# A change to a kernel

A Trainium2 kernel in Tile. Each change is traced through the code before it is run; then its result is given, and at the end why.

## The inputs

From the reference program:

~~~python
D_MODEL = 1024
BATCH = 1
SEQ = 512
DEPTH = 1
N_Q_HEADS = 16
N_KV_HEADS = 2
HEAD_DIM = 64
Q_PER_KV = N_Q_HEADS // N_KV_HEADS
WINDOW = 128
BLOCK = 128
ROPE_THETA = 500000.0
ROPE_DIM = HEAD_DIM // 4
ATTN_W = N_Q_HEADS * HEAD_DIM
KV_W = N_KV_HEADS * HEAD_DIM
CONV_CH = D_MODEL
CONV_WIDTH = 31
D_FF = 2816
PLE_DIM = 256
EPS = 1e-6
NEG_INF = -1e30
SPLIT_SIZES = (ATTN_W, KV_W, KV_W, 2 * CONV_CH, 2 * D_MODEL)
D_IN = sum(SPLIT_SIZES)
CHUNK = 64
MIX_WIDTH = D_MODEL
POOL_WIDTH = MIX_WIDTH // 2
POOL_WINDOWS = (2, 4, 8, 16)
POOL_GROUPS = len(POOL_WINDOWS)
POOL_GROUP_DIM = POOL_WIDTH // POOL_GROUPS
DN_WIDTH = MIX_WIDTH - POOL_WIDTH
DN_HEADS = 4
DN_HEAD_DIM = DN_WIDTH // DN_HEADS
CONV_K = 4
IN_COLS = POOL_WIDTH + 4 * DN_WIDTH + 2 * DN_HEADS
MEM_LEN = 256
XA_HEADS = 4
XA_HEAD_DIM = D_MODEL // XA_HEADS
D_FF_2 = 4 * D_MODEL
_drawn_inputs = setup_inputs
def setup_inputs(seed=0):
    out = dict(first_inputs(seed))
    for name, value in second_inputs(seed + 1).items():
        if name != "x":
            out[name + "_2"] = value
    return out
def setup_inputs(seed=0):
    import zlib
    import numpy as np
    out = dict(_drawn_inputs(seed))
    spreads = {}
    factors = {'q_norm': 8.0,
     'k_norm': 8.0,
     'sinks': 8.0,
     'dw_b': 4.417,
     'conv_ln_g': 2.899,
     'conv_ln_b': 8.0,
     'ffn2_norm': 2.922,
     'ple_gate_norm': 5.893,
     'a_log_2': 3.201,
     'dt_bias_2': 8.0,
     'dn_out_norm_g_2': 4.824,
     'norm_xattn_g_2': 8.0,
     'mem_norm_g_2': 8.0,
     'norm_mlp_g_2': 7.014}
    for name, (base, spread) in spreads.items():
        noise = np.random.default_rng([zlib.crc32(name.encode()), seed]).standard_normal(out[name].shape)
        drawn = base * np.exp(spread * noise) if base else spread * noise
        out[name] = __import__('jax').numpy.asarray(drawn.astype(out[name].dtype))
    for name, factor in factors.items():
        out[name] = (out[name] * factor).astype(out[name].dtype)
    return out
~~~

## The kernel

This version passes the check below. Parts that the changes do not touch are left out, as marked.

~~~python
import math
from contextlib import ExitStack
import numpy as np
import concourse.bass as bass
import concourse.tile as tile
from concourse import mybir
F32 = mybir.dt.float32
F32R = mybir.dt.float32r
AF = mybir.ActivationFunctionType
ALU = mybir.AluOpType
AX = mybir.AxisListType
P = 128
S = 512
D = 1024
ND = D // P
EPS = 1e-6
NEG = -1e30
VEC_COLS = [
    ("ffn1_norm", 8), ("mix_norm", 8), ("ffn2_norm", 8), ("ple_norm", 8), ("ple_gate_norm", 8),
    ("q_norm", 1), ("q_norm_r", 1), ("k_norm", 1), ("sinks", 16), ("dw_w", 31 * 8), ("dw_b", 8),
    ("conv_ln_g", 8), ("conv_ln_b", 8),
    ("norm_mix_g_2", 8), ("pool_scale_2", 4), ("conv_w_2", 48), ("a_log_2", 16), ("dt_bias_2", 16),
# ... lines 23 to 29 left out
NVEC = _o
CST_COLS = [
# ... lines 32 to 38 left out
NCST = _o
MIX_ORDER = [0, 1]
# ... lines 41 to 43 left out
XA_ORDER = [("w_xk_2", m) for m in range(3)]
for _h in range(4):
    for _m in (2 * _h, 2 * _h + 1):
        XA_ORDER.append(("w_xq_2", _m))
        if 3 + _m < 8:
            XA_ORDER.append(("w_xk_2", 3 + _m))
    XA_ORDER += [("w_xv_2", 2 * _h), ("w_xv_2", 2 * _h + 1)]
def unit_plan():
    plan = []
    def add(name, ids, nb=8):
        for i in ids:
            plan.append((name, i, nb))
    def ffn(tag):
        for lo, hi in ((0, 8), (8, 16), (16, 22)):
            for j in range(lo, hi):
                add(tag + "_wgu", [j, 22 + j])
            add(tag + "_wdown" + str(lo // 8), range(8), hi - lo)
    ffn("ffn1")
    add("w_in", [8, 9])
    for c in range(8):
# ... lines 64 to 68 left out
    add("w_out", range(8))
    ffn("ffn2")
    add("ple_proj", range(8), 2)
    add("ple_gate_w", range(8))
# ... lines 73 to 86 left out
class Kern:
    def __init__(self, ctx, tc, a, out, plan):
        self.tc, self.nc, self.a, self.out = tc, tc.nc, a, out
        nc = self.nc
        pool = lambda n, **k: ctx.enter_context(tc.tile_pool(name=n, **k))
        self.pc = pool("cst", bufs=1)
        self.pb = pool("big", bufs=1)
        self.pt = pool("tmp", bufs=1)
        self.pw = pool("wts", bufs=1)
        self.dr = pool("dram", bufs=1, space=bass.MemoryType.DRAM)
        self.ps = pool("psum", bufs=1, space=bass.MemoryType.PSUM)
        self.n = 0
        self.plan, self.pos = plan, 0
        self.staged, self.split_ = {}, {}
        self.bg = []
    def nm(self, s):
        self.n += 1
        return f"{s}_{self.n}"
    def big(self, s, dt=F32):
        return self.pb.tile([P, 8, S], dt, tag="b16", name=self.nm(s), bufs=5)
    def c5(self, s, bufs=10):
        return self.pm.tile([P, 542], F32, tag="c5", name=self.nm(s), bufs=bufs)
    def t2(self, s, dt=F32, cols=S, tag="t2", bufs=6):
        pool = self.pm if tag == "qs" else self.pt
        return pool.tile([P, cols], dt, tag=tag, name=self.nm(s), bufs=bufs)
    def mm(self):
        return self.ps.tile([P, S], F32, tag="mm", name=self.nm("mm"), bufs=self.MM)
    def pbig(self):
        return self.pq.tile([P, 2 * S], F32, tag="pbig", name=self.nm("pbig"), bufs=2)
    def pd(self):
        return self.pq.tile([P, S], F32, tag="pd", name=self.nm("pd"), bufs=4)
    def phase(self, name):
        ctx = ExitStack()
        self.pm = ctx.enter_context(self.tc.tile_pool(name=name, bufs=1))
        self.pq = ctx.enter_context(self.tc.tile_pool(name=name + "_ps", bufs=1, space=bass.MemoryType.PSUM))
        return ctx
    def sm(self):
        return self.ps.tile([P, S], F32, tag="sm", name=self.nm("sm"), bufs=4 - self.MM)
    def vcol(self, name, i=0, n=1):
        o = VOFF[name] + i
        return self.vec[:, o:o + n]
    def ccol(self, name, lo=0, n=None):
        o = COFF[name] + lo
        n = n if n is not None else dict(CST_COLS)[name]
        return self.cst[:, o:o + n]
    AHEAD_DMA, AHEAD_SPLIT, BOOST, MM = 4, 2, 400, 3
    def w_dma(self, i, parts=1):
        if i >= len(self.plan) or i in self.staged:
            return
        name, idx, nb = self.plan[i]
        st = self.pw.tile([P, nb * P], F32, tag="wst", name=self.nm("wst"), bufs=2)
        self.staged[i] = st
        n = nb * P // parts
        for p in range(parts):
            self.nc.sync.dma_start(st[:, p * n:p * n + n], self.a[name][idx][:, p * n:p * n + n])
    def w_split(self, i, parts=1):
        if i >= len(self.plan) or i in self.split_:
            return
        self.w_dma(i)
        nb = self.plan[i][2]
        st = self.staged[i]
        h = self.pw.tile([P, nb * P], F32R, tag="wh", name=self.nm("wh"), bufs=3)
        l = self.pw.tile([P, nb * P], F32R, tag="wl", name=self.nm("wl"), bufs=3)
        self.split_[i] = (h, l)
        n = nb * P // parts
        for p in range(parts):
            c = slice(p * n, p * n + n)
            self.nc.scalar.copy(h[:, c], st[:, c])
            self.nc.vector.tensor_tensor(out=l[:, c], in0=st[:, c], in1=h[:, c].bitcast(F32), op=ALU.subtract)
    def w_prefetch(self, n=None):
        for i in range(self.pos, self.pos + (n or self.AHEAD_SPLIT)):
            self.w_split(i)
        for i in range(self.pos, self.pos + self.AHEAD_DMA):
            self.w_dma(i)
    def w_get(self, name, idx):
        assert self.plan[self.pos][:2] == (name, idx), (self.plan[self.pos], name, idx)
        i = self.pos
        self.w_split(i)
        self.pos += 1
        self.staged.pop(i)
        return self.split_.pop(i)
    def tick(self):
        live = []
        for g in self.bg:
            try:
                next(g)
                live.append(g)
            except StopIteration:
                pass
        self.bg = live
    def drain(self):
        while self.bg:
            self.tick()
    def mark(self, label):
        pass
    def mm3(self, ps, h, l, xh, xl, first, last):
        mm = self.nc.tensor.matmul
        self.last_mm = mm(ps, h, xh, start=first, stop=False)
        mm(ps, h, xl, start=False, stop=False)
        mm(ps, l, xh, start=False, stop=last)
    def unit(self, name, idx, xs, evac, N=S, fill=0, mid=None):
        self.mark(f"{name}/{idx}")
        wh, wl = self.w_get(name, idx)
        ps = self.mm()
        nb = len(xs)
        for k, (xh, xl) in enumerate(xs):
            sl = slice(k * P, k * P + P)
            self.mm3(ps[:, :N], wh[:, sl], wl[:, sl], xh, xl, k == 0, k == nb - 1)
            if k == 0 and fill:
                self.take(fill, self.last_mm)
            if k == nb // 2 and mid:
                mid()
        with self.tc.high_priority(offset=self.BOOST):
            self.w_prefetch()
            evac(ps)
        self.tick()
    def group(self, entries, xs, part, drain=False, fill=0):
        begun = []
        for i, (name, m, evac) in enumerate(entries):
            self.mark(f"{name}/{m}")
            wh, wl = self.w_get(name, m)
            ps = self.mm()
            begun.append((wh, wl, ps, evac))
            for k in range(part):
                sl = slice(k * P, k * P + P)
                self.mm3(ps[:], wh[:, sl], wl[:, sl], *xs[k], k == 0, False)
                if k == 0 and fill:
                    self.take(fill, self.last_mm)
            with self.tc.high_priority(offset=self.BOOST):
                self.w_prefetch(max(1, min(self.AHEAD_SPLIT, 2 - i)))
            if drain:
                self.tick()
        if drain:
            self.drain()
        for wh, wl, ps, evac in begun:
            for k in range(part, len(xs)):
                sl = slice(k * P, k * P + P)
                self.mm3(ps[:], wh[:, sl], wl[:, sl], *xs[k], False, k == len(xs) - 1)
            with self.tc.high_priority(offset=self.BOOST):
                self.w_prefetch()
                evac(ps)
            if not drain:
                self.tick()
    def units(self, name, n, xs, first, part, evac, fill=0):
        if first:
            self.group([(name, m, lambda ps, m=m: evac(m, ps)) for m in range(first)], xs, part, True, fill)
        for m in range(first, n):
            self.unit(name, m, xs, lambda ps: evac(m, ps), fill=fill)
    def boost(self, n):
        return self.tc.high_priority(offset=n)
    def split(self, h, l, src, col=None):
        nc = self.nc
        if col is None:
            nc.scalar.copy(h, src)
            nc.vector.tensor_tensor(out=l, in0=src, in1=h.bitcast(F32), op=ALU.subtract)
        else:
            nc.scalar.activation(h, src, AF.Copy, scale=col)
            nc.vector.scalar_tensor_tensor(out=l, in0=src, scalar=col, in1=h.bitcast(F32),
                                           op0=ALU.mult, op1=ALU.subtract)
    def rsqrt(self, ps, n, out, N=S, after=None):
        nc = self.nc
        lnv, r0, v = self.t2("lnv")[:, :N], self.t2("r0")[:, :N], self.t2("rv")[:, :N]
        ln = nc.scalar.activation(lnv, ps, AF.Ln, scale=1.0 / n, bias=self.ccol("eps"))
        if after is not None:
            self.preload("natural_log_exp_and_others", after, ln)
        nc.vector.tensor_scalar(out=v, in0=ps, scalar1=1.0 / n, scalar2=EPS, op0=ALU.mult, op1=ALU.add)
        nc.scalar.activation(r0, lnv, AF.Exp, scale=-0.5)
        nc.scalar.square(lnv, r0)
        nc.vector.scalar_tensor_tensor(out=v, in0=v, scalar=-0.5, in1=lnv, op0=ALU.mult, op1=ALU.mult)
        nc.vector.scalar_tensor_tensor(out=out, in0=v, scalar=1.5, in1=r0, op0=ALU.add, op1=ALU.mult)
    def small(self, s, n=16):
        return self.pm.tile([P, n], F32, tag=s, name=self.nm(s))
    def rsqrt_small(self, v, out, tag, after=None):
        nc = self.nc
        n = v.shape[-1]
        lnv, r0 = (self.small(tag + k, n) for k in ("ln", "r0"))
        ln = nc.scalar.activation(lnv[:], v, AF.Ln)
        if after is not None:
            self.preload("natural_log_exp_and_others", after, ln)
        nc.scalar.activation(r0[:], lnv[:], AF.Exp, scale=-0.5)
        nc.vector.tensor_tensor(out=lnv[:], in0=r0[:], in1=r0[:], op=ALU.mult)
        nc.vector.scalar_tensor_tensor(out=lnv[:], in0=v, scalar=-0.5, in1=lnv[:], op0=ALU.mult, op1=ALU.mult)
        nc.vector.scalar_tensor_tensor(out=out, in0=lnv[:], scalar=1.5, in1=r0[:], op0=ALU.add, op1=ALU.mult)
    def preload(self, table, after, before):
        ld = self.nc.scalar.preload_act_table_set(table)
        self.order(ld, after)
        self.order(before, ld)
    def order(self, later, earlier):
        self.tc.add_manual_dep(
            later.ins, earlier.ins.name,
            mybir.DependencyInfo(mybir.DependencyClass.NoSync, mybir.DependencyReason.DATA),
            reason="order")
    def feed(self, acc, x, last, N=S):
        nc = self.nc
        if not acc:
            pool = self.pt if acc is self.acc else self.pm
            acc.append(pool.tile([P, S], F32, tag="ss", name=self.nm("ss"))[:, :N])
            self.last_sq = nc.scalar.square(acc[0], x)
            return
        sq = self.t2("sq")[:, :N]
        self.last_sq = nc.scalar.square(sq, x)
        nc.vector.tensor_tensor(out=acc[0], in0=acc[0], in1=sq, op=ALU.add)
    def norm_R(self, acc, n=D, N=S, ps=None, after=None):
        R = self.t2("R", tag="R", bufs=2)
        ps = ps or self.sm()
        self.nc.tensor.matmul(ps[:, :N], self.ccol("ones"), acc[0], start=True, stop=True)
        self.rsqrt(ps[:, :N], n, R[:, :N], N, after=after or self.last_sq)
        return R
    def norm_chunk(self, m, gname, last):
        x = self.x[:, m, :]
        self.feed(self.acc, x, last)
        if gname is not None:
            self.split(self.xh[:, m, :], self.xl[:, m, :], x, self.vcol(gname, m))
    def new_xhl(self, operand=True):
        if operand:
            self.xh, self.xl = self.big("xh", F32R), self.big("xl", F32R)
        self.acc = []
    def xs(self):
        return [(self.xh[:, k, :], self.xl[:, k, :]) for k in range(ND)]
    def resid(self, m, ps, scale, gname, last_pass):
        x = self.x[:, m, :]
        self.nc.vector.scalar_tensor_tensor(out=x, in0=ps[:], scalar=scale, in1=x, op0=ALU.mult, op1=ALU.add)
        if last_pass:
            if m == 0:
                self.new_xhl(gname is not None)
            self.norm_chunk(m, gname, m == ND - 1)
    def lazy_R(self, acc, **k):
        st = []
        def get():
            if not st:
                st.append(self.norm_R(acc, **k))
            return st[0]
        return get
    def scaled(self, ps, R, tag="t2", bufs=6, N=S):
        t = self.t2("z", tag=tag, bufs=bufs)
        self.nc.vector.tensor_tensor(out=t[:, :N], in0=ps[:, :N], in1=R[:, :N], op=ALU.mult)
        return t
    def load(self, g0):
        nc = self.nc
        self.cst = self.pc.tile([P, NCST], F32, tag="cst", name="cst")
        self.vec = self.pc.tile([P, NVEC], F32, tag="vec", name="vec")
        self.x = self.big("x")
        nc.scalar.dma_start(self.vec[:], self.a["vec"])
        nc.sync.dma_start(self.x[:, 0, :], self.a["xT"][:, 0, :])
        self.w_dma(0, 4)
        for k in range(1, ND):
            nc.sync.dma_start(self.x[:, k, :], self.a["xT"][:, k, :])
        self.w_dma(1)
        nc.sync.dma_start(self.cst[:], self.a["cst"])
        self.new_xhl()
        self.w_split(0, 4)
        for k in range(ND):
            self.split(self.xh[:, k, :], self.xl[:, k, :], self.x[:, k, :], self.vcol(g0, k))
        self.w_split(1)
        for k in range(ND):
            self.feed(self.acc, self.x[:, k, :], k == ND - 1)
    def ffn(self, tag, gnext):
        nc = self.nc
        getR = self.lazy_R(self.acc)
        xs = self.xs()
        for lo, hi in ((0, 8), (8, 16), (16, 22)):
            n = hi - lo
            hh, hl = self.big("hh", F32R), self.big("hl", F32R)
            for j in range(n):
                s = self.t2("s")
                def ev_g(ps):
                    R = getR()
                    t = self.t2("t")
                    nc.vector.tensor_tensor(out=t[:], in0=ps[:], in1=R[:], op=ALU.mult)
                    nc.scalar.activation(s[:], t[:], AF.Silu)
                def ev_u(ps):
                    R = getR()
                    t = self.t2("t")
                    nc.vector.tensor_tensor(out=t[:], in0=ps[:], in1=R[:], op=ALU.mult)
                    nc.vector.tensor_tensor(out=s[:], in0=s[:], in1=t[:], op=ALU.mult)
                    self.split(hh[:, j, :], hl[:, j, :], s[:])
                late = []
                first = lo + j == 0
                self.unit(tag + "_wgu", lo + j, xs, late.append if first else ev_g)
                self.unit(tag + "_wgu", 22 + lo + j, xs, lambda ps: ([ev_g(p) for p in late], ev_u(ps)))
            hs = [(hh[:, k, :], hl[:, k, :]) for k in range(n)]
            for m in range(ND):
                self.unit(f"{tag}_wdown{lo // 8}", m, hs,
                          lambda ps: self.resid(m, ps, 0.5, gnext, hi == 22))
    def spill_x(self):
        self.xd = self.dr.tile([P, 8, S], F32, tag="xd", name="xd")
        for k in range(ND):
            self.nc.sync.dma_start(self.xd[:, k, :], self.x[:, k, :])
    def reload_x(self):
        self.x = self.big("x")
        for k in range(ND):
            self.nc.sync.dma_start(self.x[:, k, :], self.xd[:, k, :])
    def qk_chain(self, src, gname, done):
        nc = self.nc
        sq = self.t2("sq")
        nc.scalar.square(sq[:], src[:])
        yield
        ps = self.pd()
        nc.tensor.matmul(ps[:], self.ccol("bd64"), sq[:], start=True, stop=True)
        r = self.t2("qr")
        self.rsqrt(ps[:], 64, r[:])
        nc.vector.scalar_tensor_tensor(out=src[:], in0=src[:], scalar=self.vcol(gname), in1=r[:],
                                       op0=ALU.mult, op1=ALU.mult)
        sh = self.t2("sh")
        nc.vector.stream_shuffle(sh[:], src[:], [(i ^ 8) if i < 16 else i for i in range(32)])
        nc.gpsimd.tensor_tensor(out=src[:], in0=src[:], in1=self.ccol("ropec"), op=ALU.mult)
        nc.gpsimd.tensor_tensor(out=sh[:], in0=sh[:], in1=self.ccol("ropes"), op=ALU.mult)
        yield
        nc.vector.tensor_tensor(out=src[:], in0=src[:], in1=sh[:], op=ALU.add)
        yield from done(src)
    def rope_tables(self, a):
        nc = self.nc
        self.rcg, self.rsg = a[:, 0, :], a[:, 1, :]
        nc.gpsimd.tensor_scalar(out=self.rcg, in0=self.ccol("ropec"), scalar1=self.vcol("q_norm"),
                                scalar2=None, op0=ALU.mult)
        nc.gpsimd.tensor_scalar(out=self.rsg, in0=self.ccol("ropes"), scalar1=self.vcol("q_norm_r"),
                                scalar2=None, op0=ALU.mult)
    def q_chain(self, c, ps):
        nc = self.nc
        tt = nc.vector.tensor_tensor
        src, sh = self.t2("qf", tag="qs", bufs=4), self.t2("sh")
        nc.scalar.copy(src[:], ps[:])
        nc.vector.stream_shuffle(sh[:], src[:], [(i ^ 8) if i < 16 else i for i in range(32)])
        rot = self.t2("rot")
        tt(out=rot[:], in0=src[:], in1=self.rcg, op=ALU.mult)
# ... lines 412 to 415 left out
        ps = self.pd()
        sq = self.t2("sq")
        for n in range(4):
            blk = slice(n * P, n * P + P)
            nc.tensor.transpose(ps[:, blk], src[:, blk], self.ccol("ident"))
        self.last_sq = nc.scalar.square(sq[:], ps[:])
        sums = self.q2[:, 16 * (c // 2):16 * (c // 2) + 16].rearrange("p (n h) -> p n h", n=4)
        nc.vector.tensor_reduce(sums[:, :, 2 * (c % 2):2 * (c % 2) + 2],
# ... lines 424 to 426 left out
    def q_scales(self, grp):
        nc = self.nc
        v, r = self.small("qv"), self.small(f"qsc{grp}")
        nc.vector.tensor_scalar(out=v[:], in0=self.q2[:, 16 * grp:16 * grp + 16], scalar1=1.0 / 64, scalar2=EPS,
                                op0=ALU.mult, op1=ALU.add)
        self.rsqrt_small(v[:], r[:], "q", self.last_sq)
        nc.vector.tensor_scalar(out=r[:], in0=r[:], scalar1=0.125, scalar2=None, op0=ALU.mult)
        self.q_r[grp] = r
    def k_done(self, kf):
        nc = self.nc
        ks = self.t2("ks")
        nc.sync.dma_start(ks[0:64, :], kf[64:128, :])
        nc.sync.dma_start(ks[64:128, :], kf[0:64, :])
        for g in range(2):
            for par in range(2):
                h, l = self.kph[:, g, par, :], self.kpl[:, g, par, :]
                self.split(h, l, (kf if g == par else ks)[:], self.ccol("half", par, 1))
            yield
    def v_chain(self, vT):
        nc = self.nc
        nc.gpsimd.memset(self.vpad[:], 0.0)
        yield
        ps = self.pd()
        for b in range(4):
            nc.tensor.transpose(ps[:, b * P:(b + 1) * P], vT[:, b * P:(b + 1) * P], self.ccol("ident"))
        psv = ps[:].rearrange("p (b g d) -> p b g d", b=4, g=2)
        for g in range(2):
            for par in range(2):
                nc.scalar.copy(self.vpad[:, :, g, par, par * 64:par * 64 + 64], psv[:, :, g, :])
    def attn_a(self, grp, b):
        nc = self.nc
        g = grp // 2
        k0 = max(b - 1, 0) * P
        mask = self.ccol("amask", 0 if b == 0 else 256, 256)
        s = self.pm.tile([P, 4, 256], F32, tag="s", name=self.nm("s"), bufs=2)
        st = self.pm.tile([P, 20], F32, tag="st", name=self.nm("st"), bufs=3)
        mx, nm, sm, es, rc = (st[:, 4 * i:4 * i + 4] for i in range(5))
        for hf in range(2):
            ps = self.pd()
# ... lines 466 to 486 left out
        for j in range(4):
            if j < self.NORM_ACT:
                nc.scalar.activation(s[:, j, :], s[:, j, :], AF.Copy, scale=rc[:, j:j + 1])
            else:
                nc.vector.tensor_scalar(out=s[:, j, :], in0=s[:, j, :], scalar1=rc[:, j:j + 1],
                                        scalar2=None, op0=ALU.mult)
        return s
    NORM_ACT = 2
    def attn_b(self, s):
        nc = self.nc
        pt = self.pm.tile([P, 2, 2, 2, P], F32, tag="pt", name=self.nm("pt"), bufs=1)
        for kb in range(2):
            ps = self.pd()
            for j in range(4):
                nc.tensor.transpose(ps[:, j * P:j * P + P], s[:, j, kb * P:kb * P + P], self.ccol("ident"))
            nc.scalar.copy(pt[:, kb].rearrange("p b c d -> p (b c d)"), ps[:])
        return pt
    def attn_c(self, grp, b, pt):
# ... lines 505 to 507 left out
        ps = self.sm()
# ... lines 509 to 517 left out
    def attention(self):
        steps = [(grp, b) for grp in range(4) for b in range(4)]
        live = []
        while steps or live:
            for e in live:
                e[0] += 1
# ... lines 524 to 527 left out
            live = [e for e in live if e[0] < 3]
            if steps and steps[0][0] in self.q_r:
                live.append([0, steps[0], self.attn_a(*steps.pop(0))])
            yield
    def conv_taps(self, c):
        nc = self.nc
        u, y = self.u.pop(c), self.c5("y")[:, :S]
        w = lambda j: self.vcol("dw_w", c * 31 + j, 1)
        pool = c in self.POOL_CONV
        eng = nc.gpsimd if pool else nc.vector
        yield eng.tensor_scalar(out=y, in0=u[:, 30:542], scalar1=w(30), scalar2=self.vcol("dw_b", c),
                                op0=ALU.mult, op1=ALU.add)
        for j in range(30):
            if pool:
# ... lines 542 to 544 left out
                yield r
            else:
                yield eng.scalar_tensor_tensor(out=y, in0=u[:, j:j + S], scalar=w(j), in1=y,
                                               op0=ALU.mult, op1=ALU.add)
        self.y[c] = y
        if len(self.y) == 2:
            self.s1 = self.t2("s1", tag="qs", bufs=4)
            first = next(k for k in self.y if k != c)
            self.nc.gpsimd.tensor_tensor(out=self.s1[:], in0=self.y[first], in1=y, op=ALU.add)
        elif len(self.y) > 2:
            self.nc.gpsimd.tensor_tensor(out=self.s1[:], in0=self.s1[:], in1=y, op=ALU.add)
    def conv_fill(self, chunks):
        for c in chunks:
            while c not in self.u:
                yield None
            yield from self.conv_taps(c)
    def take(self, counts, dep):
        for fill, n in zip(self.fill, counts):
            for _ in range(n):
                r = next(fill, None)
                if r is None:
                    break
                if dep is not None:
                    self.order(r, dep)
    def layer_norm(self):
        nc = self.nc
        ps = self.pd()
# ... lines 572 to 575 left out
        for c in range(ND):
            y = self.y[c]
            nc.vector.tensor_tensor(out=y, in0=y, in1=mu[:], op=ALU.subtract)
            if c == 0:
                nc.scalar.square(ss[:], y)
            else:
                sq = self.t2("sq")
                last = nc.scalar.square(sq[:], y)
                nc.vector.tensor_tensor(out=ss[:], in0=ss[:], in1=sq[:], op=ALU.add)
        for _ in range(self.LN_WAIT):
            yield
        ps = self.pd()
        nc.tensor.matmul(ps[:], self.ccol("ones"), ss[:], start=True, stop=True)
        R = self.t2("Rl", tag="R", bufs=2)
        self.rsqrt(ps[:], D, R[:], after=last)
        self.ch, self.cl = self.big("ch", F32R), self.big("cl", F32R)
        for c in range(ND):
# ... lines 593 to 597 left out
    def normed(self, gname, R):
        nc = self.nc
        h, l = self.big("xnh", F32R), self.big("xnl", F32R)
        for k in range(ND):
            t = self.t2("xn")
            nc.vector.scalar_tensor_tensor(out=t[:], in0=self.x[:, k, :], scalar=self.vcol(gname, k), in1=R[:],
                                           op0=ALU.mult, op1=ALU.mult)
            self.split(h[:, k, :], l[:, k, :], t[:])
        return [(h[:, k, :], l[:, k, :]) for k in range(ND)]
    def mix(self, gnext):
        nc = self.nc
        ctx = self.phase("mixp")
        self.spill_x()
        getR = self.lazy_R(self.acc)
        xs = self.xs()
        self.kph = self.pm.tile([P, 2, 2, S], F32R, tag="kph", name="kph")
        self.kpl = self.pm.tile([P, 2, 2, S], F32R, tag="kpl", name="kpl")
        self.vpad = self.pm.tile([P, 4, 2, 2, P], F32, tag="vpad", name="vpad")
# ... lines 616 to 625 left out
        self.fill = [self.conv_fill([c for c in range(ND) if (c in self.POOL_CONV) == p]) for p in (False, True)]
        F = self.FILL
        for c in range(ND):
            t = self.t2("tcb", tag="qs", bufs=4)
            def ev_cb(ps):
                z = ps if c else self.scaled(ps, getR())
                nc.scalar.activation(t[:], z[:], AF.Tanh, scale=0.5)
            def ev_ca(ps):
                z = ps if c else self.scaled(ps, getR())
                u = self.u[c] = self.c5("u")
                nc.vector.memset(u[:, :30], 0.0)
                nc.vector.scalar_tensor_tensor(out=u[:, 30:542], in0=t[:], scalar=1.0, in1=z[:],
                                               op0=ALU.add, op1=ALU.mult)
# ... lines 639 to 645 left out
        tgd = self.dr.tile([P, 8, S], F32, tag="tgd", name="tgd")
        for i in MIX_ORDER:
            def ev_gb(ps):
                t = self.t2("gb")
                nc.scalar.activation(t[:], ps[:], AF.Tanh, scale=0.5)
                nc.sync.dma_start(tgd[:, i - 34, :], t[:])
# ... lines 652 to 662 left out
        def ev_a(m, ps):
            nc.vector.scalar_tensor_tensor(out=a[:, m, :], in0=a[:, m, :], scalar=1.0, in1=ps[:],
                                           op0=ALU.add, op1=ALU.mult)
# ... lines 666 to 669 left out
        def ev_c(m):
            def ev(ps):
                tg = self.t2("tg", tag="qs", bufs=4)
                nc.sync.dma_start(tg[:], tgd[:, m, :])
                nc.vector.scalar_tensor_tensor(out=tg[:], in0=tg[:], scalar=1.0, in1=ps[:],
                                               op0=ALU.add, op1=ALU.mult)
                nc.vector.tensor_tensor(out=tg[:], in0=tg[:], in1=a[:, m, :], op=ALU.add)
                self.split(mh[:, m, :], ml[:, m, :], tg[:])
            return ev
# ... lines 679 to 685 left out
    LN_WAIT = 6
    LN_AT, POOL_CONV, FILL = 6, (0, 3, 6), ((5, 3), (0, 2), (6, 1), (7, 0), (5, 0))
    def ple(self, gnext):
        nc = self.nc
        ctx = self.phase("plep")
        pr = self.pm.tile([P, 2, S], F32, tag="pr", name="pr")
        ph = self.pm.tile([P, 2, S], F32R, tag="ph", name="ph")
        pl = self.pm.tile([P, 2, S], F32R, tag="pl", name="pl")
# ... lines 694 to 696 left out
        es, acc, getR = [], [], self.lazy_R(self.acc)
        for m in range(ND):
            def ev(ps):
                e = self.c5("e", 8)[:, :S]
                (nc.vector.tensor_copy if m > 4 else nc.scalar.copy)(e, ps[:])
                self.feed(acc, e, m == ND - 1)
                es.append(e)
            self.unit("ple_proj", m, [(ph[:, k, :], pl[:, k, :]) for k in range(2)], ev)
        getE, xs = self.lazy_R(acc, ps=self.pd()), self.xs()
        for m in range(ND):
            def ev2(ps):
                RE, R = getE(), getR()
# ... lines 709 to 721 left out
    def bc(self, col, n):
        return col.rearrange("p (a c) -> p a c", c=1).to_broadcast([P, n, P])
    def msk(self, name):
        return self.ccol(name).rearrange("p (a c) -> p a c", a=1).to_broadcast([P, 4, P])
    def dn(self, s):
        return self.pm.tile([P, 4, P], F32, tag=s, name=self.nm(s), bufs=4)
# ... lines 728 to 732 left out
        ps = self.sm()
# ... lines 734 to 761 left out
        ps = self.sm()
# ... lines 763 to 770 left out
    def conv4(self, raw, ch, out):
        nc = self.nc
        w = lambda j: self.vcol("conv_w_2", ch * 4 + j, 1)
        nc.scalar.activation(out, raw[:, 3:515], AF.Copy, scale=w(3))
        for j in range(3):
            nc.vector.scalar_tensor_tensor(out=out, in0=raw[:, j:j + S], scalar=w(j), in1=out,
                                           op0=ALU.mult, op1=ALU.add)
    def token_squares(self, chunk, j):
        nc = self.nc
        yield
        ps = self.pd()
        sq = self.t2("sq")
        for n in range(4):
            blk = slice(n * P, n * P + P)
            nc.tensor.transpose(ps[:, blk], chunk[:, blk], self.ccol("ident"))
        for n in range(4):
            blk = slice(n * P, n * P + P)
            self.last_sq = nc.scalar.activation(
                sq[:, blk], ps[:, blk], AF.Square, accum_out=self.qk2[:, j + 4 * n:j + 4 * n + 1])
    def dn_scales(self):
        tt = self.nc.vector.tensor_tensor
        v, r = (self.pm.tile([P, 32], F32, tag=t, name=t) for t in ("qkv", "qkr"))
# ... lines 793 to 802 left out
    def dn_chunk(self, n, st):
        nc = self.nc
        tt = nc.vector.tensor_tensor
        mm, tr = nc.tensor.matmul, nc.tensor.transpose
# ... lines 807 to 821 left out
        ps = self.pd()
# ... lines 823 to 827 left out
        ps = self.pd()
# ... lines 829 to 834 left out
        T = self.pm.tile([P, 4, P // 2], F32, tag="T", name=self.nm("T"), bufs=4)
        ps = self.pd()
# ... lines 837 to 841 left out
        ps = self.pd()
# ... lines 843 to 850 left out
        H = P // 2
        def halves(t, l, odd):
            w = 1 << l
            return t.rearrange("p (b two w) -> p b two w", two=2, w=w)[:, :, odd, :]
        def packed(t, l):
            return t.rearrange("p (b w) -> p b w", w=1 << l)
        def a1_evac(ps, l):
            for h in range(4):
                stt(out=halves(A1[:, h, :], l, 0), in0=packed(ps[:, h * H:h * H + H], l), scalar=col(self.g_br, h),
                    in1=halves(lvl(l), l, 0), op0=ALU.mult, op1=ALU.mult)
        ps = self.pd()
# ... lines 862 to 869 left out
        ps = self.pd()
# ... lines 871 to 875 left out
        def keys():
            ps = self.pd()
            for h in range(4):
                tr(ps[:, hs(h)], kT(h), ident)
            st["kd"], st["w"] = self.dn("kd"), self.kq[:, 0:4, blk]
            for h in range(4):
                nc.scalar.activation(st["w"][:, h, :], ps[:, hs(h)], AF.Copy, scale=col(self.g_bg, h))
            for h in range(4):
                nc.scalar.activation(st["kd"][:, h, :], ps[:, hs(h)], AF.Copy, scale=col(self.g_kd, h))
        def values():
            ps = self.pd()
            for h in range(4):
                tr(ps[:, hs(h)], self.vz[:, h, blk], ident)
            st["u"] = self.vz[:, 0:4, blk]
            for h in range(4):
                nc.scalar.activation(st["u"][:, h, :], ps[:, hs(h)], AF.Copy, scale=col(self.g_beta, h))
# ... lines 892 to 913 left out
        ps = self.pd()
# ... lines 915 to 917 left out
        ps = self.pd()
# ... lines 919 to 923 left out
    def dn_scan(self, sts):
        nc = self.nc
        mm = nc.tensor.matmul
        r3 = lambda t: t.rearrange("p (h c) -> p h c", h=4)
        hs = lambda h: slice(h * P, h * P + P)
        St = self.pm.tile([P, 4, P], F32, tag="St", name="St")
# ... lines 930 to 959 left out
    def dn_out(self, n, po):
# ... lines 961 to 964 left out
        sc = self.pm.tile([P, 12], F32, tag="osc", name=self.nm("osc"), bufs=2)
# ... lines 966 to 978 left out
        ps = self.pd()
# ... lines 980 to 985 left out
    def pool_chunk(self, g, raw):
# ... lines 987 to 996 left out
        ct = self.pm.tile([P, 16], F32, tag="pct", name=self.nm("pct"))
# ... lines 998 to 1003 left out
        ps = self.pd()
        nc.tensor.matmul(ps[:], self.wpool[:, g * P:g * P + P], t[:], start=True, stop=True)
        self.split(self.yp[:, g, :], self.yp[:, 4 + g, :], ps[:], self.vcol("pool_scale_2", g))
    def mix2(self, gnext):
        nc = self.nc
        ctx = self.phase("mix2p")
        self.spill_x()
        getR = self.lazy_R(self.acc)
        xs = self.xs()
        self.lvl = self.pm.tile([P, 7 * P], F32, tag="lvl", name="lvl")
# ... lines 1014 to 1018 left out
        def raw(ps, pad):
            t = self.c5("raw", 4)
            nc.gpsimd.memset(t[:, :pad], 0.0)
            nc.vector.tensor_tensor(out=t[:, pad:pad + S], in0=ps[:], in1=getR()[:], op=ALU.mult)
            return t
        self.yp = self.big("yp", F32R)
        def ev_u(g):
            return lambda ps: self.bg.append(self.pool_chunk(g, raw(ps, 16)))
        self.group([("w_in_2", 20, lambda ps: self.bg.append(self.gates(self.scaled(ps, getR())))),
# ... lines 1028 to 1031 left out
            def ev_z(ps):
                z = self.vz[:, 4 + h, :]
                nc.vector.tensor_tensor(out=z, in0=ps[:], in1=getR()[:], op=ALU.mult)
                nc.scalar.activation(z, z, AF.Silu)
                nc.vector.tensor_scalar(out=z, in0=z, scalar1=self.vcol("dn_out_norm_g_2"), scalar2=None,
                                        op0=ALU.mult)
# ... lines 1038 to 1041 left out
        def staggered():
            self.dn_scales()
            live = []
            while chunks or live:
                if chunks:
                    live.append(chunks.pop(0))
                live = [g for g in live if self.alive(g)]
                yield
        for base, ch0, dst, off in ((8, 4, self.kq, 0), (4, 0, self.kq, 4), (12, 8, self.vz, 0)):
            for h in range(4):
                def ev(ps):
                    c = dst[:, off + h, :]
                    self.conv4(raw(ps, 3), ch0 + h, c)
                    nc.scalar.activation(c, c, AF.Silu)
                    if dst is self.kq:
                        self.bg.append(self.token_squares(c, h + 4 * off))
                self.unit("w_in_2", base + h, xs, ev)
            if off == 4:
                self.bg.append(staggered())
        self.yd = self.big("yd", F32R)
        self.bg.append(self.dn_scan(sts))
        self.reload_x()
        ys = [(self.yp[:, k, :], self.yp[:, 4 + k, :]) for k in range(4)]
        for m in range(ND):
            while len(self.ready) < 2:
                self.tick()
            self.unit("w_out_20", m, ys, lambda ps: self.resid(m, ps, 1.0, None, False))
        self.drain()
        ys = [(self.yd[:, k, :], self.yd[:, 4 + k, :]) for k in range(4)]
        self.bg.append(self.mem_prep())
        for m in range(ND):
            self.unit("w_out_21", m, ys, lambda ps: self.resid(m, ps, 1.0, gnext, True))
        ctx.close()
    def alive(self, g):
        try:
            next(g)
            return True
        except StopIteration:
            return False
    def xhead(self, h):
        nc = self.nc
        qh, ql = (t[:, 2 * h:2 * h + 2, :] for t in (self.oh, self.ol))
        s = self.pm.tile([P, 4, 256], F32, tag="xs", name=self.nm("xs"), bufs=2)
        for hf in range(2):
# ... lines 1086 to 1092 left out
            st = self.pm.tile([P, 6], F32, tag="xst", name=self.nm("xst"), bufs=4)
            nm, sm, rc = (st[:, 2 * i:2 * i + 2] for i in range(3))
            p2 = ps[:].rearrange("p (a c) -> p a c", a=2)
            nc.vector.tensor_reduce(nm, p2, axis=AX.X, op=ALU.max, negate=True)
# ... lines 1097 to 1106 left out
        pth = self.pm.tile([P, 2, S], F32R, tag="pth", name=self.nm("pth"), bufs=1)
        ptl = self.pm.tile([P, 2, S], F32R, tag="ptl", name=self.nm("ptl"), bufs=1)
# ... lines 1109 to 1121 left out
    def mem_prep(self):
        nc = self.nc
        M = 256
        mem = self.big("mem", F32R)[:].rearrange("p c (h t) -> p h c t", h=2)
        macc, raw = self.pm.tile([P, M], F32, tag="msum", name="msum"), []
        for i in range(4):
            raw.append(self.c5("memr", 4)[:, :S].rearrange("p (k t) -> p k t", k=2))
            nc.sync.dma_start(raw[i], self.a["memT"][:, 2 * i:2 * i + 2, :])
        for k in range(ND):
            with self.tc.high_priority(offset=self.BOOST):
                src = raw[k // 2][:, k % 2, :]
                sq = self.pm.tile([P, M], F32, tag="msq", name=self.nm("msq"))[:]
                nc.gpsimd.tensor_tensor(out=macc[:] if k == 0 else sq, in0=src, in1=src, op=ALU.mult)
                if k:
                    nc.gpsimd.tensor_tensor(out=macc[:], in0=macc[:], in1=sq, op=ALU.add)
# ... lines 1137 to 1140 left out
        for _ in range(0):
            yield
        self.mem = ops, self.norm_R([macc[:]], N=M, after=self.last_sq)
    last_mm = None
    mem = None
    def xa(self, gnext):
        nc = self.nc
        ctx = self.phase("xap")
        xacc, xs = self.acc, self.xs()
        self.spill_x()
        M = 256
        if self.mem is None:
            self.bg.append(self.mem_prep())
            self.drain()
        ms, RM = self.mem
        self.xk = self.pm.tile([P, 2, 8, M], F32R, tag="xk", name="xk")
        self.xv = self.pm.tile([P, 2, 2, D], F32R, tag="xv", name="xv")
        def v_tr(m, t):
            yield
            ps = self.pd()
            for mb in range(2):
                nc.tensor.transpose(ps[:, mb * P:mb * P + P], t[:, mb * P:mb * P + P], self.ccol("ident"))
            self.split(self.xv[:, 0, :, m * P:m * P + P], self.xv[:, 1, :, m * P:m * P + P],
                       ps[:, :M].rearrange("p (a c) -> p a c", a=2))
        getR = self.lazy_R(xacc)
        self.oh, self.ol = self.big("oh", F32R), self.big("ol", F32R)
        for name, m in XA_ORDER:
            def ev_k(ps):
                t = self.scaled(ps, RM, N=M)
                self.split(self.xk[:, 0, m, :], self.xk[:, 1, m, :], t[:, :M])
            def ev_q(ps):
                t = self.scaled(ps, getR())
                self.split(self.oh[:, m, :], self.ol[:, m, :], t[:])
            def ev_v(ps):
                self.bg.append(v_tr(m, self.scaled(ps, RM, N=M)))
            if name == "w_xq_2":
                self.unit(name, m, xs, ev_q)
            else:
                self.unit(name, m, ms, ev_k if name == "w_xk_2" else ev_v, N=M)
            if name == "w_xv_2" and m % 2 == 0:
                self.bg.append(self.xhead(m // 2))
        self.reload_x()
        os_ = [(self.oh[:, k, :], self.ol[:, k, :]) for k in range(ND)]
        self.units("w_xo_2", ND, os_, self.FIRST_XO, 6,
                   lambda m, ps: self.resid(m, ps, 1.0, gnext, True))
        ctx.close()
    FIRST_XO = 3
    def mlp(self):
        nc = self.nc
        getR = self.lazy_R(self.acc)
        xs = self.xs()
        for s in range(4):
            hh, hl = self.big("hh", F32R), self.big("hl", F32R)
            for j in range(8):
                def ev(ps):
                    t = self.t2("t")
                    nc.vector.scalar_tensor_tensor(out=t[:], in0=ps[:], scalar=0.0, in1=getR()[:],
                                                   op0=ALU.max, op1=ALU.mult)
                    nc.scalar.square(t[:], t[:])
                    self.split(hh[:, j, :], hl[:, j, :], t[:])
                self.unit("w_up_2", 8 * s + j, xs, ev)
            hs = [(hh[:, k, :], hl[:, k, :]) for k in range(8)]
            for m in range(ND - (s == 3)):
                self.unit(f"w_down_2{s}", m, hs, lambda ps: self.resid(m, ps, 1.0, None, s == 3))
                if s == 3:
                    x = self.x[:, m, :]
                    nc.scalar.activation(x, x, AF.Copy, scale=self.vcol("final_norm_g_2", m))
        self.final(hs)
    def final(self, hs):
# ... lines 1210 to 1212 left out
        H = S // 2
        half = [slice(0, H), slice(H, S)]
        ps, rs = [self.mm()[:, :H] for _ in half], [self.sm()[:, :H], self.mm()[:, :H]]
        sqs = [self.t2("sq")[:, :H] for _ in half]
        def part(i, ks):
            for k in ks:
                sl = slice(k * P, k * P + P)
                self.mm3(ps[i], wh[:, sl], wl[:, sl], *(t[:, half[i]] for t in hs[k]), k == 0, k == ND - 1)
        def ones(i, src, **k):
            nc.tensor.matmul(rs[i], self.ccol("ones"), src, **k)
        def chunk(i):
            x = self.x[:, ND - 1, half[i]]
            nc.vector.tensor_tensor(out=x, in0=ps[i], in1=x, op=ALU.add)
            self.last_sq = nc.scalar.square(sqs[i], x)
            nc.gpsimd.tensor_scalar(out=x, in0=x, scalar1=self.vcol("final_norm_g_2", ND - 1), scalar2=None,
                                    op0=ALU.mult)
        def norm(i):
            ones(i, sqs[i], start=False, stop=True)
            R = self.t2("R", tag="R", bufs=2)[:, :H]
            self.rsqrt(rs[i], D, R, H, after=None if i else self.last_sq)
            for m in range(ND):
                x = self.x[:, m, half[i]]
                (nc.gpsimd if m in self.OUT_POOL[i] else nc.vector).tensor_tensor(out=x, in0=x, in1=R, op=ALU.mult)
                if m % 2:
                    queue = nc.scalar if i and m % 4 == 3 else nc.sync
                    queue.dma_start(self.out[:, m - 1:m + 1, half[i]], self.x[:, m - 1:m + 1, half[i]])
        part(0, range(ND))
        chunk(0)
        part(1, range(2))
        for i in range(2):
            ones(i, self.acc[0][:, half[i]], start=True, stop=False)
        part(1, range(2, 4))
        norm(0)
        part(1, range(4, ND))
        chunk(1)
        norm(1)
    OUT_POOL = (2, 4, 6), (0, 5)
    def store_x(self):
        for k in range(ND):
            self.nc.sync.dma_start(self.out[:, k, :], self.x[:, k, :])
ALL = ("ffn1", "mix", "ffn2", "ple", "mix2", "xa", "mlp")
FIRST = ("ffn1_norm", "mix_norm", "ffn2_norm", "ple_gate_norm", "norm_mix_g_2", "norm_xattn_g_2",
         "norm_mlp_g_2")
def program(tc, a, out, stages=ALL, plan=None):
    plan = plan or unit_plan()
    gain = dict(zip(ALL, FIRST + (None,)))
    nxt = dict(zip(ALL, FIRST[1:] + (None,)))
    with ExitStack() as ctx:
        K = Kern(ctx, tc, a, out, plan)
        ctx.enter_context(tc.manual_schedule(engines={mybir.EngineType.PE}))
        K.load(gain[stages[0]])
        for s in stages:
            if s in ("ffn1", "ffn2"):
                K.ffn(s, nxt[s])
            elif s == "mlp":
                K.mlp()
            else:
                getattr(K, s)(nxt[s])
        if stages[-1] != "mlp":
            K.store_x()
def tile_w(w, k0=0, k1=None):
    w = w[k0:k1]
    k, m = w.shape
    return np.ascontiguousarray(
        w.reshape(k // P, P, m // P, P).transpose(2, 1, 0, 3).reshape(m // P, P, k))
def cols(v):
    return np.asarray(v).reshape(-1, P).T
def constants():
    c = {}
    f = np.float32
    i = np.arange(P)
    c["ident"] = np.eye(P, dtype=f)
    c["ones"] = np.ones((P, P), f)
    c["bd64"] = (i[:, None] // 64 == i[None] // 64).astype(f)
    qi, kj = i[:, None], np.arange(256)[None]
    m0 = np.where(kj <= qi, 0.0, NEG)
    m1 = np.where((kj > qi) & (kj <= qi + 128), 0.0, NEG)
    c["amask"] = np.concatenate([m0, m1], 1).astype(f)
# ... lines 1291 to 1302 left out
    for l in range(7):
        s = 1 << l
        j, r = i[:, None], i[None]
        lv.append(-((j // (2 * s) == r // (2 * s)) & (r % (2 * s) < s) & (j % (2 * s) >= s)).astype(f))
    lvl = np.ascontiguousarray(np.concatenate(lv, 1))
    t = np.arange(16)
# ... lines 1309 to 1312 left out
def layout(inp):
# ... lines 1314 to 1318 left out
    for t in ("ffn1", "ffn2"):
        a[t + "_wgu"] = tile_w(g[t + "_wgu"][0])
        for s, (lo, hi) in enumerate(((0, 8), (8, 16), (16, 22))):
            a[f"{t}_wdown{s}"] = tile_w(g[t + "_wdown"][0], lo * P, hi * P)
    for n in ("w_in", "attn_proj", "conv_proj", "w_out", "ple_proj", "ple_gate_w", "w_xk_2", "w_xv_2",
              "w_xq_2", "w_xo_2", "w_up_2"):
# ... lines 1325 to 1348 left out
    for n in ("a_log_2", "dt_bias_2"):
        v[n] = np.broadcast_to(np.tile(g[n][0], 4), (P, 16))
    a["vec"] = np.ascontiguousarray(np.concatenate([v[n] for n, _ in VEC_COLS], 1))
    a["cst"], a["lvl"] = constants()
    return a
def kernel(**inputs):
    import concourse.bacc as bacc
    from concourse.bass_utils import run_bass_kernel_spmd
    arrays = layout(inputs)
    nc = bacc.Bacc("TRN2", target_bir_lowering=False, num_devices=1)
    a = {k: nc.dram_tensor(k, v.shape, mybir.dt.from_np(v.dtype), kind="ExternalInput").ap()
         for k, v in arrays.items()}
    out = nc.dram_tensor("out", (P, ND, S), F32, kind="ExternalOutput").ap()
    with tile.TileContext(nc) as tc:
        program(tc, a, out)
    r = run_bass_kernel_spmd(nc, [arrays], core_ids=[0])
# ... lines 1365 to 1367 left out
~~~

## The check

Each version is built for the chip and then run in the instruction-level simulator with its race detector on. The run must end, and the outputs must be finite and agree with the reference within bounds. A version can fail by a data race, a semaphore race, a deadlock, NaN or inf, wrong values, a read of memory that it has not written, or a refusal by the build. The simulator fills memory that was never written with NaN and refuses most reads of bytes that still belong to an earlier tile. Tile gives a tile its slot at its first write; tiles of one tag take their slots in the order in which the code first writes them, while other ready work may be reordered; a deadlock over slots is found when the kernel is built.

## Change 1, to the kernel above

~~~diff
--- before.py
+++ after.py
@@ -111,8 +111,6 @@
         return pool.tile([P, cols], dt, tag=tag, name=self.nm(s), bufs=bufs)
     def mm(self):
         return self.ps.tile([P, S], F32, tag="mm", name=self.nm("mm"), bufs=self.MM)
-    def pbig(self):
-        return self.pq.tile([P, 2 * S], F32, tag="pbig", name=self.nm("pbig"), bufs=2)
     def pd(self):
         return self.pq.tile([P, S], F32, tag="pd", name=self.nm("pd"), bufs=4)
     def phase(self, name):
@@ -151,8 +149,9 @@
         n = nb * P // parts
         for p in range(parts):
             c = slice(p * n, p * n + n)
-            self.nc.scalar.copy(h[:, c], st[:, c])
+            r = self.nc.scalar.copy(h[:, c], st[:, c])
             self.nc.vector.tensor_tensor(out=l[:, c], in0=st[:, c], in1=h[:, c].bitcast(F32), op=ALU.subtract)
+        return r
     def w_prefetch(self, n=None):
         for i in range(self.pos, self.pos + (n or self.AHEAD_SPLIT)):
             self.w_split(i)
@@ -184,10 +183,10 @@
         self.last_mm = mm(ps, h, xh, start=first, stop=False)
         mm(ps, h, xl, start=False, stop=False)
         mm(ps, l, xh, start=False, stop=last)
-    def unit(self, name, idx, xs, evac, N=S, fill=0, mid=None):
+    def unit(self, name, idx, xs, evac, N=S, fill=0, mid=None, ps=None):
         self.mark(f"{name}/{idx}")
         wh, wl = self.w_get(name, idx)
-        ps = self.mm()
+        ps = ps or self.mm()
         nb = len(xs)
         for k, (xh, xl) in enumerate(xs):
             sl = slice(k * P, k * P + P)
@@ -232,8 +231,6 @@
             self.group([(name, m, lambda ps, m=m: evac(m, ps)) for m in range(first)], xs, part, True, fill)
         for m in range(first, n):
             self.unit(name, m, xs, lambda ps: evac(m, ps), fill=fill)
-    def boost(self, n):
-        return self.tc.high_priority(offset=n)
     def split(self, h, l, src, col=None):
         nc = self.nc
         if col is None:
@@ -326,22 +323,26 @@
         self.cst = self.pc.tile([P, NCST], F32, tag="cst", name="cst")
         self.vec = self.pc.tile([P, NVEC], F32, tag="vec", name="vec")
         self.x = self.big("x")
-        nc.scalar.dma_start(self.vec[:], self.a["vec"])
+        nc.scalar.preload_act_table_set("natural_log_exp_and_others")
+        nc.scalar.dma_start(self.vec[:, :ND], self.a["vec"][:, :ND])
         nc.sync.dma_start(self.x[:, 0, :], self.a["xT"][:, 0, :])
         self.w_dma(0, 4)
         for k in range(1, ND):
             nc.sync.dma_start(self.x[:, k, :], self.a["xT"][:, k, :])
-        self.w_dma(1)
+        self.w_dma(1, 4)
         nc.sync.dma_start(self.cst[:], self.a["cst"])
+        nc.sync.dma_start(self.vec[:, ND:], self.a["vec"][:, ND:])
         self.new_xhl()
         self.w_split(0, 4)
         for k in range(ND):
             self.split(self.xh[:, k, :], self.xl[:, k, :], self.x[:, k, :], self.vcol(g0, k))
-        self.w_split(1)
+        last = self.w_split(1, 4)
         for k in range(ND):
             self.feed(self.acc, self.x[:, k, :], k == ND - 1)
-    def ffn(self, tag, gnext):
-        nc = self.nc
+            self.order(self.last_sq, last)
+    def ffn(self, tag, gnext, early=False):
+        nc = self.nc
+        ctx, held = self.phase(tag + "p"), []
         getR = self.lazy_R(self.acc)
         xs = self.xs()
         for lo, hi in ((0, 8), (8, 16), (16, 22)):
@@ -349,25 +350,34 @@
             hh, hl = self.big("hh", F32R), self.big("hl", F32R)
             for j in range(n):
                 s = self.t2("s")
-                def ev_g(ps):
+                def ev_g(ps, s=s):
                     R = getR()
                     t = self.t2("t")
                     nc.vector.tensor_tensor(out=t[:], in0=ps[:], in1=R[:], op=ALU.mult)
                     nc.scalar.activation(s[:], t[:], AF.Silu)
-                def ev_u(ps):
+                def ev_u(ps, s=s, j=j):
                     R = getR()
                     t = self.t2("t")
                     nc.vector.tensor_tensor(out=t[:], in0=ps[:], in1=R[:], op=ALU.mult)
                     nc.vector.tensor_tensor(out=s[:], in0=s[:], in1=t[:], op=ALU.mult)
                     self.split(hh[:, j, :], hl[:, j, :], s[:])
-                late = []
-                first = lo + j == 0
-                self.unit(tag + "_wgu", lo + j, xs, late.append if first else ev_g)
-                self.unit(tag + "_wgu", 22 + lo + j, xs, lambda ps: ([ev_g(p) for p in late], ev_u(ps)))
+                if early and lo + j == 0:
+                    held = []
+                    self.unit(tag + "_wgu", 0, xs, lambda ps: held.append((ev_g, ps)), ps=self.pd())
+                    self.unit(tag + "_wgu", 22, xs, lambda ps: held.append((ev_u, ps)), ps=self.pd())
+                    continue
+                mid = getR if held else None
+                self.unit(tag + "_wgu", lo + j, xs, ev_g, mid=mid)
+                with self.tc.high_priority(offset=self.BOOST):
+                    while held:
+                        ev, ps = held.pop(0)
+                        ev(ps)
+                self.unit(tag + "_wgu", 22 + lo + j, xs, ev_u)
             hs = [(hh[:, k, :], hl[:, k, :]) for k in range(n)]
             for m in range(ND):
                 self.unit(f"{tag}_wdown{lo // 8}", m, hs,
                           lambda ps: self.resid(m, ps, 0.5, gnext, hi == 22))
+        ctx.close()
     def spill_x(self):
         self.xd = self.dr.tile([P, 8, S], F32, tag="xd", name="xd")
         for k in range(ND):
@@ -1263,7 +1273,7 @@
         K.load(gain[stages[0]])
         for s in stages:
             if s in ("ffn1", "ffn2"):
-                K.ffn(s, nxt[s])
+                K.ffn(s, nxt[s], s == stages[0])
             elif s == "mlp":
                 K.mlp()
             else:
~~~

### Trace

1. The hunks in order.
- `pbig` removed: a helper for tag "pbig" in `self.pq`.
- `w_split` keeps the last `scalar.copy` as `r` and returns it.
- `unit` gains `ps=None`; `ps = ps or self.mm()`.
- `boost` removed.
- `load`: a table preload is added on ScalarE; `vec` is loaded in two DMAs (columns 0..7 from scalar, 8.. from sync); `w_dma(1, 4)` and `w_split(1, 4)`; every `feed` square is ordered after `last`.
- `ffn`: opens a phase (SBUF pool plus PSUM pool `ffn1p_ps`). With `early`, units 0 and 22 write "pd" tiles and their evacuations are held until after unit 1; `getR` is called as `mid`. Touches tags "t2", "mm", "sm", "pd", "R".
- `program`: `early` is true only for ffn1.

2. Removed helpers. No printed line calls `pbig` or `boost`; every printed site uses `self.tc.high_priority` directly. The left-out bodies (attn_a, xhead and others) cannot be examined.

3. `vec` split. Who writes the column read first? `g0` is "ffn1_norm", the first entry of `VEC_COLS`, 8 columns, so offset 0..7 = `vec[:, :ND]`, written by the scalar DMA. Columns 8.. are written by the sync DMA. The two ranges are disjoint and cover the tile, and Tile tracks each reader. The row slices have a contiguous last dimension; legal.

4. `w_split(1, 4)`. `nb` = 8, `n` = 1024 // 4 = 256, four slices 0..1023, the same as the four DMA parts. Unit 1 is not yet in `split_`, so the loop runs and `last` is an instruction. Inside, `self.w_dma(i)` returns at once because 1 is staged. `order(self.last_sq, last)` puts eight squares after a copy on the same engine, matching program order. The copy needs `wst` slot 2 of 2 and `wh` slot 2 of 3, both free; no cycle forms. The preload touches no tile and uses the builder already called in `preload`.

5. PSUM banks. "mm" 3 + "sm" `4 - self.MM` = 1 + "pd" 4 = 8 banks of 2 KiB, each tile [128, 512] fp32. The Trainium skill, "PSUM — Partial Sum Buffer", gives 8 banks per partition, so it fits exactly. In ffn2 no "pd" tile is made. `ps or self.mm()` has the same form as `ps or self.sm()` in `norm_R`, which `ple` feeds with `self.pd()`. After `ctx.close()` `self.pm` is stale, but `feed` uses `self.pt` when `acc is self.acc`, and the next stage opens its own phase.

6. Closures. `ev_g(ps, s=s)` and `ev_u(ps, s=s, j=j)` bind j = 0 and s0; `hh`, `hl` are unchanged until `lo` advances. The plan order 0, 22, 1, 23 is kept, so the assert in `w_get` holds. Each pd group starts with `start=first` at k = 0, in its own bank. Values are right if the schedule exists.

7. Tag "t2", `bufs=6`, ffn1, in creation order: s0 (j = 0, unwritten), s1, then `mid` at k = 8 // 2 = 4 of unit 1 calls `getR`: `lnv`, `r0`, `rv`. Then `ev_g` of unit 1: t_a. Then held: t_b, t_c. Slots come at first write, in code-write order:
- lnv, rv, r0 (released once R is written)
- t_a, s1 (Silu)
- t_b, s0 (Silu)
- t_c; then s0 and t_c are released after the multiply and split
- t_d for unit 23; s1 released.

Can six slots be held by tiles that wait on a seventh? At t_b: live s1, t_b, then s0: 3. At t_c: s1, s0, t_c: 3. At t_d: s1, t_d. Before R: lnv, rv, r0 = 3, and all earlier "sq" tiles are consumed by the adds into `acc[0]`. Even if slots were handed round-robin by creation (s0, s1, lnv, r0, rv, t_a fill six), t_b would follow s0, which needs t_b; that would deadlock. But a slot is given at first write from the free pool, and s0 is written after t_b, so s0 holds nothing at that moment. Round-robin in write order gives lnv, rv, r0, t_a, s1, t_b, then s0 on lnv's slot, t_c on rv's, t_d on r0's, all released. The suspicion ends here.

8. PE order, fixed by `manual_schedule` for PE: unit 0 (pd 1), unit 22 (pd 2), unit 1 k = 0..4 (mm 1), the ones-matmul into "sm", unit 1 k = 5..7, unit 23 (mm 2). The ones-matmul needs `cst` and `acc[0]`, both from `load`, whose squares need only x and `last`. Its `start=True` clears bits in the "sm" bank only, a different bank from mm 1, so the open group of unit 1 keeps accumulating. "sm" is read by ScalarE (Ln) and VectorE; Tile serialises such a same-bank pair of two engines within one tile.

9. Weight slots. "wh"/"wl" have 3. Plan index 2 is split after unit index 0 (`pos` = 1, range 1..2), slot 3. Index 3 is split after index 1 and takes index 0's slot, released by PE matmuls already earlier in PE order. "wst" `bufs=2`: DMA 2 waits for split 0, DMA 3 for split 1. These DMAs are traced after `cst` and the `vec` tail on sync. Does holding the evacuations block a weight release? No: releases depend on the splits and the matmuls, not on evacuation.

10. Table ordering. `norm_R` uses `after or self.last_sq`, the eighth square; the preload comes after it and before Ln. In `mid`, `getR` runs outside the boost, which alters priority only. Edges: last copy → squares → table load → Ln; the load is traced after Ln, but no edge leads back, so no cycle forms.

11. Later trips. j = 2: `held` is empty, `mid` is None, the while loop is skipped; live t2 tiles are s2 plus one t. For lo = 8 and 16, `lo + j == 0` is false. The last trip, lo = 16, j = 5, runs units 21 and 43 with mm rotating over 3 slots. ffn2 has `early` false: unit 0's `ev_g` calls `getR` directly, so PE runs unit 0, ones-matmul, unit 22; `acc` was completed by `resid` of the previous stage. R has tag "R", `bufs=2`, one tile per ffn as before. The two pd tiles are read in the held evacuations, well before `ctx.close()`.

12. Weighing. No fault is shown by the printed lines. The riskiest new access is the late read of pd 1 with t_b and the late first write of s0 in the six-slot "t2" tag; it is closed by `nc.scalar.activation(s[:], t[:], AF.Silu)` being the first write of s0, after t_b already has its slot, with at most three or four tiles live. Residual risk lies in a left-out caller of `boost` or `pbig` and in the full 8-bank PSUM budget. The version should pass.

Verdict before the run: it passes the check (chance of passing: 82 in 100).

### Result

The version passed the check.

## Why change 1 passed

A near version read memory that it had not written, or went out of bounds:

~~~text
RuntimeError: Attempt to read data for sbuf tensor hh_18_166 (id: 25) accessed memory that's uninitialized
~~~

From that version to this one:

~~~diff
--- before.py
+++ after.py
@@ -351,10 +351,10 @@
             for j in range(n):
                 s = self.t2("s")
-                def ev_g(ps):
+                def ev_g(ps, s=s):
                     R = getR()
                     t = self.t2("t")
                     nc.vector.tensor_tensor(out=t[:], in0=ps[:], in1=R[:], op=ALU.mult)
                     nc.scalar.activation(s[:], t[:], AF.Silu)
-                def ev_u(ps):
+                def ev_u(ps, s=s, j=j):
                     R = getR()
                     t = self.t2("t")
@@ -369,7 +369,8 @@
                 mid = getR if held else None
                 self.unit(tag + "_wgu", lo + j, xs, ev_g, mid=mid)
-                while held:
-                    ev, ps = held.pop(0)
-                    ev(ps)
+                with self.tc.high_priority(offset=self.BOOST):
+                    while held:
+                        ev, ps = held.pop(0)
+                        ev(ps)
                 self.unit(tag + "_wgu", 22 + lo + j, xs, ev_u)
             hs = [(hh[:, k, :], hl[:, k, :]) for k in range(n)]
~~~

The weakest place is the deferred evacuation in `ffn`. With `early`, units 0 and 22 only do `held.append((ev_g, ps))` and `held.append((ev_u, ps))` and then `continue`. The held functions are called one trip later, when the loop has rebound `s` to a new tile and `j` to 1.

The deciding rule comes from the code: a nested function reads `s` and `j` when it is called, unless they are bound as defaults. `def ev_g(ps, s=s)` and `def ev_u(ps, s=s, j=j)` fix them at trip 0, so `self.split(hh[:, j, :], hl[:, j, :], s[:])` still writes chunk 0.

The near version had plain `def ev_g(ps)` and `def ev_u(ps)`. Its held calls used trip 1's `s` and wrote `hh[:, 1, :]`, so nothing wrote `hh[:, 0, :]`. The other difference, the `high_priority` block around `while held`, changes priority only and does not change which chunk is written. Counting `nm` calls through `load` gives 17, so `hh_18_166` is ffn1's first `hh`. The message does not name the reader; it is likely the first down-projection matmul, which reads `hs[0]`.

The kernel before the change also had the plain closures. There the deferred `ev_g` call over `late` ran inside the same `j` trip, so the names had not moved.

The chip was not run; the simulator pass settles nothing about it.

The trace in hindsight. Step 6 decided it: it saw that the defaults bind j = 0 and s0. Step 12 ranked the "t2" slots as the riskiest access, while the near run shows the closure binding was the place that broke. Step 2 rested on left-out bodies. Steps 4 (the preload) and 5 (`ps or self.mm()`) leaned on forms already in the passing code. The pass settles the open doubts for the build and the simulator: no executed caller of `boost` or `pbig` remains, 3 + 1 + 4 = 8 PSUM banks fit, and the six "t2" slots give no deadlock.

To carry over. When a change holds an evacuation closure past the loop trip that defined it, check that every loop name it reads (tile and index) is bound at definition. Then list which call writes each chunk of the destination before its first reader.
